# A change to a kernel

A Trainium2 kernel in raw Bass for eight cores. Each change is traced through the code before it is run; then its result is given, and at the end why.

## The inputs

From the reference program:

~~~python
D_MODEL = 1024
BATCH = 8
SEQ = 2048
DEPTH = 1
DEC_BATCH = 128
DEC_SEQ = 1
PAST_LEN = 16384
PAGE_SIZE = 128
POOL_WINDOWS = (2, 4, 8, 16)
N_POOL_GROUPS = len(POOL_WINDOWS)
POOL_WIDTH = D_MODEL // 2
POOL_GROUP = POOL_WIDTH // N_POOL_GROUPS
POOL_STATE = max(POOL_WINDOWS) - 1
GMLP_WIDTH = D_MODEL // 2
N_GMLP_GROUPS = 4
GMLP_GROUP = GMLP_WIDTH // N_GMLP_GROUPS
CHUNK = 128
D_FF = -(-8 * D_MODEL // (3 * 256)) * 256
IN_WIDTH = POOL_WIDTH + 2 * GMLP_WIDTH + 2 * D_MODEL
EPS = 1e-6
kernel_name = "pool_gmlp_gated_hybrid_step"
def setup_inputs(seed: int = 0) -> dict:
    key = jax.random.key(seed)
    ks = jax.random.split(key, 20)
    f32 = jnp.float32
    def nrm(k, shape, scale):
        return jax.random.normal(k, shape, f32) * scale
    def gain(k, shape):
        return 1.0 + 0.02 * jax.random.normal(k, shape, f32)
    return {
        "x_prompt": nrm(ks[0], (BATCH, SEQ, D_MODEL), 1.0),
        "x_sample": nrm(ks[1], (DEC_BATCH, DEC_SEQ, D_MODEL), 1.0),
        "state_pool": nrm(ks[2], (DEPTH, DEC_BATCH, POOL_STATE, POOL_WIDTH), 1.0),
        "w_in": nrm(ks[3], (DEPTH, D_MODEL, IN_WIDTH), D_MODEL ** -0.5),
        "g_mix": gain(ks[4], (DEPTH, D_MODEL)),
        "w_pool": nrm(ks[5], (DEPTH, N_POOL_GROUPS, POOL_GROUP, POOL_GROUP), POOL_GROUP ** -0.5),
        "s_pool": gain(ks[6], (DEPTH, POOL_WIDTH)),
        "w_s": nrm(ks[7], (DEPTH, N_GMLP_GROUPS, CHUNK, CHUNK), CHUNK ** -0.5),
        "b_s": gain(ks[8], (DEPTH, N_GMLP_GROUPS, CHUNK)),
        "g_v": gain(ks[9], (DEPTH, GMLP_WIDTH)),
        "w_pool_out": nrm(ks[10], (DEPTH, POOL_WIDTH, D_MODEL), POOL_WIDTH ** -0.5),
        "w_gmlp_out": nrm(ks[11], (DEPTH, GMLP_WIDTH, D_MODEL), GMLP_WIDTH ** -0.5),
        "w_out": nrm(ks[12], (DEPTH, D_MODEL, D_MODEL), D_MODEL ** -0.5),
        "g_ffn": gain(ks[13], (DEPTH, D_MODEL)),
        "w_gate": nrm(ks[14], (DEPTH, D_MODEL, D_FF), D_MODEL ** -0.5),
        "w_up": nrm(ks[15], (DEPTH, D_MODEL, D_FF), D_MODEL ** -0.5),
        "w_down": nrm(ks[16], (DEPTH, D_FF, D_MODEL), D_FF ** -0.5),
        "g_final": gain(ks[17], (D_MODEL,)),
    }
~~~

## The kernel

This version passes the check below. Parts that the changes do not touch are left out, as marked.

~~~python
import numpy as np
from contextlib import ExitStack
import concourse.bass as bass
import concourse.mybir as mybir
from concourse.bass_utils import run_bass_kernel_spmd
F32 = mybir.dt.float32
BF16 = mybir.dt.bfloat16
AF = mybir.ActivationFunctionType
ALU = mybir.AluOpType
D = 1024
DFF = 2816
NF = DFF // 128
SEQ = 2048
NSMP = 16
NCORES = 8
TPS = 1024
NSUP = SEQ // TPS
TW = TPS + NSMP
EPS = 1e-6
NSLOT = 4
SLOT_ELEMS = 4096
NBANK = 8
ENGS = ('sp', 'pool', 'act', 'dve', 'pe')
class Prog:
    def __init__(self):
        self.streams = {e: [] for e in ENGS}
        self.seq = {e: 0 for e in ENGS}
        self.waited = {e: {} for e in ENGS}
        self.lw = {}
        self.rd = {}
        self.dcnt = {}
    def _deps(self, eng, reads, writes):
        deps = []
        for r in reads:
            t = self.lw.get(r)
            if t is not None:
                deps.append(t)
        for w in writes:
            t = self.lw.get(w)
            if t is not None:
                deps.append(t)
            deps.extend(self.rd.get(w, ()))
        need = {}
        for (sk, val, peng) in deps:
            if peng == 'pe' and eng == 'pe':
                continue
            if self.waited[eng].get(sk, 0) >= val:
                continue
            if need.get(sk, 0) < val:
                need[sk] = val
        for sk, val in need.items():
            self.waited[eng][sk] = val
        return list(need.items())
    def _commit(self, tok, reads, writes):
        for r in reads:
            self.rd.setdefault(r, []).append(tok)
        for w in writes:
            self.lw[w] = tok
            self.rd[w] = []
    def op(self, eng, fn, reads=(), writes=()):
        waits = self._deps(eng, reads, writes)
        self.seq[eng] += 1
        sk = 'E_' + eng
        tok = (sk, self.seq[eng], eng)
        self._commit(tok, reads, writes)
        self.streams[eng].append((waits, fn, sk, 1))
        return tok
    def dma(self, q, fn, sk, reads=(), writes=()):
        waits = self._deps(q, reads, writes)
        self.dcnt[sk] = self.dcnt.get(sk, 0) + 16
        tok = (sk, self.dcnt[sk], None)
        self._commit(tok, reads, writes)
        self.streams[q].append((waits, fn, sk, 16))
        return tok
    def wait_all(self, eng, sks):
        waits = [(sk, self.dcnt[sk]) for sk in sks if self.dcnt.get(sk, 0) > 0]
        self.streams[eng].append((waits, None, None, 0))
    def sem_keys(self):
        keys = ['E_' + e for e in ('pool', 'act', 'dve', 'pe')]
        keys += sorted(self.dcnt.keys())
        return keys
    def run(self, eng, e, sems):
        for (waits, fn, sk, inc) in self.streams[eng]:
            for (wk, val) in waits:
                e.wait_ge(sems[wk], val)
            if fn is None:
                continue
            ins = fn(e)
            ins.then_inc(sems[sk], inc)
def build_nc():
    nc = bass.Bass("TRN2", target_bir_lowering=False)
    def din(name, shape):
        return nc.dram_tensor(name, list(shape), F32, kind="ExternalInput").ap()
    def dout(name, shape):
        return nc.dram_tensor(name, list(shape), F32, kind="ExternalOutput").ap()
    xp = din("xp", [SEQ, D])
    xs = din("xs", [NSMP, D])
    st = din("st", [NSMP * 15, 512])
    w_in = din("w_in", [D, 3584])
    g_mix = din("g_mix", [1, D])
    w_pool = din("w_pool", [4, 128, 128])
    s_pool = din("s_pool", [1, 512])
    w_s = din("w_s", [4, 128, 128])
    b_s = din("b_s", [1, 512])
    g_v = din("g_v", [1, 512])
    w_po = din("w_po", [512, D])
    w_go = din("w_go", [512, D])
    w_out = din("w_out", [D, D])
    g_ffn = din("g_ffn", [1, D])
    w_gate = din("w_gate", [D, DFF])
    w_up = din("w_up", [D, DFF])
    w_down = din("w_down", [DFF, D])
    g_fin = din("g_fin", [1, D])
    c_ident = din("c_ident", [128, 128])
    c_mask = din("c_mask", [128, 128])
    c_invcnt = din("c_invcnt", [128, 64])
    c_sel = din("c_sel", [120, 128])
    yp = dout("yp", [SEQ, D])
    ys = dout("ys", [NSMP, D])
    npp = dout("npp", [15, 512])
    nps = dout("nps", [NSMP, 15, 512])
    nvs = dout("nvs", [NSMP, 512])
    win_v = w_in.rearrange("(k p) m -> p k m", p=128)
    wpo_v = w_po.rearrange("(k p) m -> p k m", p=128)
    wgo_v = w_go.rearrange("(k p) m -> p k m", p=128)
    wout_v = w_out.rearrange("(k p) m -> p k m", p=128)
    wgate_v = w_gate.rearrange("(k p) m -> p k m", p=128)
    wup_v = w_up.rearrange("(k p) m -> p k m", p=128)
    wdown_v = w_down.rearrange("(f p) m -> p f m", p=128)
    st3 = st.rearrange("(b k) c -> b k c", k=15)
    es = ExitStack()
    with es:
        def sb(name, shape, dt):
            return es.enter_context(nc.sbuf_tensor(name, list(shape), dt))
        def ps(name, shape, dt):
            return es.enter_context(nc.psum_tensor(name, list(shape), dt))
        xbuf = sb("xbuf", [128, 9, D], F32)
        hT = sb("hT", [128, 8, TW], BF16)
        ovl = sb("ovl", [128, 25408], BF16)
        AB = sb("AB", [128, 2, 16 + TPS], F32)
        shr = sb("shr", [128, 2 * (16 + TPS)], F32)
# ... lines 142 to 146 left out
        AB_RES = [('ab', a_, k_) for a_ in range(2) for k_ in ('h', 0, 1, 2)]
        SHR_RES = ['t1', 't2'] + [('gab', a_, b_) for a_ in range(2) for b_ in range(2)]
        xstage_res = [AB_RES, AB_RES, SHR_RES, SHR_RES]
        ring = sb("ring", [128, NSLOT, SLOT_ELEMS], BF16)
        gmix_rep = sb("gmix_rep", [128, D], F32)
        gffn_rep = sb("gffn_rep", [128, D], F32)
        gfin_rep = sb("gfin_rep", [128, D], F32)
        gv_rep = sb("gv_rep", [128, 512], F32)
        ident_f = sb("ident_f", [128, 128], F32)
        ident_b = sb("ident_b", [128, 128], BF16)
        mask_f = sb("mask_f", [128, 128], F32)
        invcnt = sb("invcnt", [128, 4, 16], F32)
        sel = sb("sel", [120, 2, 4, 16], F32)
        stb = sb("stb", [120, 2, 512], F32)
        spT = sb("spT", [128, 4], F32)
        w00rep = sb("w00rep", [128, 4], F32)
        b0rep = sb("b0rep", [128, 4], F32)
        wpool_b = sb("wpool_b", [128, 4, 128], BF16)
        ws_nat = sb("ws_nat", [128, 4, 128], BF16)
        wsT = sb("wsT", [128, 4, 128], BF16)
        bs_rep = sb("bs_rep", [128, 4, 128], BF16)
        mhalf = sb("mhalf", [128, 1], F32)
        NCOL = 96
        ss = sb("ss", [128, NCOL], F32)
        ms = sb("ms", [128, NCOL], F32)
        rs = sb("rs", [128, NCOL], F32)
        halo = sb("halo", [128, 4, 16], F32)
        aTs = sb("aTs", [128, 4, 16], F32)
        stmp = sb("stmp", [128, 16], F32)
        tmp16 = sb("tmp16", [128, 16], F32)
        hb = sb("hb", [128, 2, D], BF16)
        junk = sb("junk", [128, 2, D], BF16)
        ftmp = sb("ftmp", [128, 2, 512], F32)
        gab = shr[:, 0:2048].rearrange("p (a b c) -> p a b c", a=2, b=2)
        vout = sb("vout", [16, 512], F32)
        nppbuf = sb("nppbuf", [16, 512], F32)
        npsbuf = sb("npsbuf", [16, 512], F32)
        o = 0
        pooled = ovl[:, o:o + 4 * TW].rearrange("p (g t) -> p g t", g=4); o += 4 * TW
        paT = ovl[:, o:o + 4 * TW].rearrange("p (g t) -> p g t", g=4); o += 4 * TW
        vtok = ovl[:, o:o + 9 * 512].rearrange("p (n c) -> p n c", n=9); o += 9 * 512
        sgT = ovl[:, o:o + 4 * TW].rearrange("p (g t) -> p g t", g=4); o += 4 * TW
        mergedT = ovl[:, o:o + 8 * TW].rearrange("p (g t) -> p g t", g=8); o += 8 * TW
        assert o <= 25408
        actT = ovl[:, 0:NF * TW].rearrange("p (f t) -> p f t", f=NF)
        PS = [ps("ps%d" % i, [128, 512], F32) for i in range(NBANK)]
        PSB = [p[:, :].bitcast(BF16).rearrange("p (k t) -> p k t", k=8) for p in PS]
        P = Prog()
        state = {'bank': 0, 'col': 0, 'hb': 0, 'ft': 0, 'ga': 0, 'cp': 0, 'jk': 0, 'yb': 0}
        held = set()
        def bank():
            while True:
                b = state['bank']
                state['bank'] = (b + 1) % NBANK
                if b not in held:
                    return b
        def newcol():
            c = state['col']
            state['col'] += 1
            assert c < NCOL
            return c
        def nxt(key, n):
            v = state[key]
            state[key] = (v + 1) % n
            return v
        def slot_view(slot, off, k, m):
            return ring[:, slot, off:off + k * m].rearrange("p (k m) -> p k m", k=k)
        blocks = []
        carry = {}
        for s in range(NSUP):
            for cb in (2, 0, 1):
                blocks.append([(0, 8, 512, win_v[:, :, cb * 512:(cb + 1) * 512])])
            for q in range(4):
                blocks.append([(0, 8, 256, win_v[:, :, 1536 + q * 256:1536 + (q + 1) * 256]),
                               (2048, 8, 256, win_v[:, :, 2560 + q * 256:2560 + (q + 1) * 256])])
                blocks.append([(0, 4, 256, wpo_v[:, :, q * 256:(q + 1) * 256]),
                               (1024, 4, 256, wgo_v[:, :, q * 256:(q + 1) * 256])])
            for half in range(2):
                blocks.append([(0, 8, 512, wout_v[:, :, half * 512:(half + 1) * 512])])
            for j in range(NF // 2):
                blocks.append([(0, 8, 256, wgate_v[:, :, j * 256:(j + 1) * 256]),
                               (2048, 8, 256, wup_v[:, :, j * 256:(j + 1) * 256])])
            for (f0, nf) in ((0, 6), (6, 8), (14, 8)):
                for half in range(2):
                    blocks.append([(0, nf, 512, wdown_v[:, f0:f0 + nf, half * 512:(half + 1) * 512])])
        rstate = {'issued': 0, 'next': 0}
        def ring_issue(j):
            slot = j % NSLOT
            for pi, (off, k, m, src) in enumerate(blocks[j]):
                dst = slot_view(slot, off, k, m)
                P.dma('pool',
                      (lambda e, dst=dst, src=src: e.dma_start(out=dst, in_=src)),
                      'w%d' % slot, reads=(), writes=[('ring', slot, pi)])
            fin = ('w%d' % slot, P.dcnt['w%d' % slot], None)
            for pi in range(len(blocks[j])):
                P.lw[('ring', slot, pi)] = fin
            rstate['issued'] = j + 1
        def ring_next():
            j = rstate['next']
            rstate['next'] += 1
            assert j < rstate['issued']
            slot = j % NSLOT
            return j, slot, [('ring', slot, 0), ('ring', slot, 1)]
        def ring_release(j):
            if j + NSLOT < len(blocks):
                assert rstate['issued'] == j + NSLOT
                ring_issue(j + NSLOT)
        cres = []
        def cdma(q, dst, src, res, noncontig=False, own=None):
            def fn(e, dst=dst, src=src):
                if noncontig:
                    with nc.allow_non_contiguous_dma(reason="tiny constant"):
                        return e.dma_start(out=dst, in_=src)
                return e.dma_start(out=dst, in_=src)
            if own is not None:
                P.dma(q, fn, own, reads=(), writes=[res])
                return
            sk = {'sp': 'cst', 'act': 'csta', 'pool': 'cstp'}[q]
            P.dma(q, fn, sk, reads=(), writes=[res])
            cres.append((sk, res))
        def xload(sidx, slot):
            R = 128 if slot < 8 else NSMP
            src = xp[sidx * TPS + slot * 128:sidx * TPS + (slot + 1) * 128, :] if slot < 8 else xs[:, :]
            P.dma('sp', (lambda e: e.dma_start(out=xbuf[:R, slot, :], in_=src)),
                  'x%d' % slot, reads=(), writes=[('x', slot, 0), ('x', slot, 1)])
        cdma('act', gmix_rep[:, :], g_mix[0:1, :].partition_broadcast(128), 'gmix', own='c_gmix')
        for slot in range(4):
            xload(0, slot)
        cdma('pool', ident_b[:, :], c_ident[:, :], 'ident_b', own='c_idb')
        for slot in range(4, 9):
            xload(0, slot)
        cdma('act', ident_f[:, :], c_ident[:, :], 'ident_f')
        cdma('act', mask_f[:, :], c_mask[:, :], 'mask_f')
        cdma('act', invcnt[:, :, :], c_invcnt.rearrange("p (g t) -> p g t", g=4), 'invcnt')
        cdma('act', sel[:, :, :, :], c_sel.rearrange("p (h g t) -> p h g t", h=2, g=4), 'sel')
        cdma('act', stb[:, 0, :], st[0:120, :], 'stb')
        cdma('act', stb[:, 1, :], st[120:240, :], 'stb1')
        cdma('sp', spT[:, :], s_pool.rearrange("o (g p) -> p (o g)", p=128), 'spT', True)
        cdma('sp', gv_rep[:, :], g_v[0:1, :].partition_broadcast(128), 'gv')
        cdma('sp', w00rep[:, :], w_s[:, 0, 0:1].rearrange("g o -> o g").partition_broadcast(128), 'w00', True)
        cdma('sp', b0rep[:, :], b_s.rearrange("o (g i) -> o g i", g=4)[:, :, 0].partition_broadcast(128), 'b0', True)
        def late_pool_consts():
            cdma('pool', wpool_b[:, :, :], w_pool.rearrange("g c d -> c g d"), 'wpool', own='c_wpool')
            cdma('pool', ws_nat[:, :, :], w_s.rearrange("g i j -> i g j"), 'ws_nat', own='c_wsnat')
            cdma('pool', bs_rep[:, :, :].rearrange("p g i -> p (g i)"), b_s[0:1, :].partition_broadcast(128),
                 'bs_rep', own='c_bsrep')
            for j in range(1, NSLOT):
                ring_issue(j)
        cdma('sp', gffn_rep[:, :], g_ffn[0:1, :].partition_broadcast(128), 'gffn')
        cdma('sp', gfin_rep[:, :], g_fin[0:1, :].partition_broadcast(128), 'gfin')
        for (sk, res) in cres:
            P.lw[res] = (sk, P.dcnt[sk], None)
        ring_issue(0)
        P.dma('sp', lambda e: e.dma_start(out=nps[:, 0:14, :], in_=st3[:, 1:15, :]), 'omisc')
        P.op('dve', lambda e: e.memset(ss[:, :], 0.0), writes=[('ss', c) for c in range(NCOL)])
        P.op('dve', lambda e: e.memset(mhalf[:, :], -0.5), writes=['mhalf'])
        def mm_group(out, lhs_fn, rhs_fn, n):
            def fn(e):
                ins = None
                for i in range(n):
                    ins = e.matmul(out=out, lhsT=lhs_fn(i), rhs=rhs_fn(i), start=(i == 0), stop=(i == n - 1))
                return ins
            return fn
        def rstd_stages(src_ap, R, width, src_res):
            k = newcol()
            def st_sq():
                ji = nxt('jk', 2)
                P.op('act', lambda e: e.activation(out=junk[:R, ji, 0:width], in_=src_ap, func=AF.Square,
                                                   accum_out=ss[:R, k:k + 1]),
                     reads=list(src_res), writes=[('ss', k), ('junk', ji)])
            def st_rs():
                P.op('dve', lambda e: e.tensor_scalar(out=ms[:R, k:k + 1], in0=ss[:R, k:k + 1],
                                                      scalar1=1.0 / width, scalar2=EPS,
                                                      op0=ALU.mult, op1=ALU.add),
                     reads=[('ss', k)], writes=[('ms', k)])
                P.op('pool', lambda e: e.tensor_tensor(out=rs[:R, k:k + 1], in0=ms[:R, k:k + 1],
                                                       in1=mhalf[:R, 0:1], op=ALU.pow),
                     reads=[('ms', k), 'mhalf'], writes=[('rs', k)])
            return k, st_sq, st_rs
        def rstd_chain(src_ap, R, width, src_res):
            k, a, b = rstd_stages(src_ap, R, width, src_res)
            a()
            b()
            return k
        def norm_stages(slot, R, col0, grep, gres, copy_eng=None, src=None, src_res=None):
            xres = [('x', slot, 0), ('x', slot, 1)] if src_res is None else list(src_res)
            xsrc = xbuf[:R, slot, :] if src is None else src
            k, st_sq, st_rs = rstd_stages(xsrc, R, D, xres)
            box = {}
            def st_h():
                hi = nxt('hb', 2)
                box['hi'] = hi
                P.op('dve', lambda e: e.scalar_tensor_tensor(out=hb[:R, hi, :], in0=xsrc,
                                                             scalar=rs[:R, k:k + 1], in1=grep[:R, :],
                                                             op0=ALU.mult, op1=ALU.mult),
                     reads=xres + [('rs', k), gres], writes=[('hb', hi)])
            def st_tr():
                hi = box['hi']
                b = bank()
                def trf(e):
                    ins = None
                    for kc in range(8):
                        ins = e.transpose(out=PSB[b][:, kc, :R], in_=hb[:R, hi, kc * 128:(kc + 1) * 128],
                                          identity=ident_b[:R, :R])
                    return ins
                P.op('pe', trf, reads=[('hb', hi), 'ident_b'], writes=[('ps', b)])
                src = PSB[b][:, :, :R]
                dst = hT[:, :, col0:col0 + R]
                ce = copy_eng if copy_eng is not None else 'act'
                if ce == 'act':
                    P.op('act', lambda e: e.activation(out=dst, in_=src, func=AF.Copy),
                         writes=[('hT', slot, 0), ('hT', slot, 1), ('ps', b)])
                else:
                    P.op('dve', lambda e: e.tensor_copy(out=dst, in_=src),
                         writes=[('hT', slot, 0), ('hT', slot, 1), ('ps', b)])
            return [st_sq, st_rs, st_h, st_tr]
        def pipeline(steps, lags):
            n = len(steps)
            for i in range(n + max(lags)):
                for si in range(len(lags)):
                    t = i - lags[si]
                    if 0 <= t < n:
                        steps[t][si]()
        def hT_res(tl):
            r = []
            for t in tl:
                r += [('hT', t, 0), ('hT', t, 1)]
            return r
        def ws_prep():
            wb_ = bank()
            def ws_tr(e):
                ins = None
                for g in range(4):
                    ins = e.transpose(out=PSB[wb_][:, g, :], in_=ws_nat[:, g, :], identity=ident_b[:, :])
                return ins
            P.op('pe', ws_tr, reads=['ws_nat', 'ident_b'], writes=[('ps', wb_)])
            for g in range(4):
                P.op('dve', lambda e, g=g: e.tensor_tensor(out=wsT[:, g, :], in0=PSB[wb_][:, g, :], in1=mask_f[:, :],
                                                           op=ALU.mult),
                     reads=['mask_f'], writes=[('wsT', g), ('ps', wb_)])
        for s in range(NSUP):
# ... lines 388 to 396 left out
            wv = slot_view(cslot, 0, 8, 512)
            def c_tile(slot, R, col0, wv=wv, cres_=cres_):
                b = bank()
                P.op('pe', mm_group(PS[b][:R, :],
                                    lambda i, col0=col0, R=R: hT[:, i, col0:col0 + R],
                                    lambda i, wv=wv: wv[:, i, :], 8),
                     reads=cres_ + hT_res([slot]), writes=[('ps', b)])
                fi = nxt('ft', 2)
                P.op('act', lambda e, b=b, fi=fi, R=R: e.activation(out=ftmp[:R, fi, :], in_=PS[b][:R, :],
                                                                   func=AF.Gelu_apprx_tanh),
                     reads=[], writes=[('ftmp', fi), ('ps', b)])
                k = rstd_chain(ftmp[:R, fi, :], R, 512, [('ftmp', fi)])
                if slot < 8:
                    P.op('dve', lambda e, fi=fi, R=R, k=k, slot=slot: e.scalar_tensor_tensor(
                        out=vtok[:R, slot, :], in0=ftmp[:R, fi, :], scalar=rs[:R, k:k + 1], in1=gv_rep[:R, :],
                        op0=ALU.mult, op1=ALU.mult),
                         reads=[('ftmp', fi), ('rs', k), 'gv'], writes=[('vtok', slot)])
                else:
                    P.op('dve', lambda e, fi=fi, R=R, k=k: e.scalar_tensor_tensor(
                        out=vout[:R, :], in0=ftmp[:R, fi, :], scalar=rs[:R, k:k + 1], in1=gv_rep[:R, :],
                        op0=ALU.mult, op1=ALU.mult),
                         reads=[('ftmp', fi), ('rs', k), 'gv'], writes=['vout'])
                    P.op('dve', lambda e, R=R, slot=slot: e.tensor_copy(out=vtok[:R, slot, :], in_=vout[:R, :]),
                         reads=['vout'], writes=[('vtok', slot)])
                    P.dma('sp', lambda e: e.dma_start(out=nvs[:, :], in_=vout[:NSMP, :]), 'omisc', reads=['vout'])
            if s == 0:
                pipeline([norm_stages(slot, R, col0, gmix_rep, 'gmix') for (slot, R, col0) in tts],
                         [0, 1, 2, 3])
                late_pool_consts()
            if s == 0:
                for (slot, R, col0) in tts:
                    c_tile(slot, R, col0)
                ws_prep()
            else:
                nsd = carry['nsd45']
                for c_ in (0, 1):
                    c_tile(*tts[c_])
                for t_ in (6, 7):
                    nsd[t_][3]()
                for (slot, R, col0) in tts[2:]:
                    c_tile(slot, R, col0)
            ring_release(cj)
            bj, bslot, bres = ring_next()
            wv = slot_view(bslot, 0, 8, 512)
            b4_list = []
            deferred_ops = []
            npp_pending = []
            for g in range(4):
# ... lines 445 to 449 left out
                else:
                    P.op('dve', lambda e, ai=ai, g=g: e.tensor_copy(out=AB[:, ai, 0:16], in_=halo[:, g, :]),
                         reads=[('halo', g)], writes=[('ab', ai, 'h')])
                for ci, (c0, W, tl) in enumerate(nts):
                    b = bank()
                    P.op('pe', mm_group(PS[b][:, :W],
                                        lambda i, g=g, wv=wv: wv[:, i, g * 128:(g + 1) * 128],
                                        lambda i, c0=c0, W=W: hT[:, i, c0:c0 + W], 8),
                         reads=bres + hT_res(tl), writes=[('ps', b)])
                    Wp = min(W, TPS - c0)
                    P.op('act', lambda e, b=b, ai=ai, c0=c0, W=Wp: e.activation(
                        out=AB[:, ai, 16 + c0:16 + c0 + W], in_=PS[b][:, :W], func=AF.Copy),
                         reads=[], writes=[('ab', ai, ci), ('ps', b)])
                    if Wp < W:
                        P.op('act', lambda e, b=b, g=g, Wp=Wp, W=W: e.activation(
                            out=aTs[:, g, :], in_=PS[b][:, Wp:W], func=AF.Copy),
                             reads=[], writes=[('aTs', g), ('ps', b)])
                while npp_pending:
                    npp_pending.pop(0)()
                def pool_chain(g=g, w=w, ai=ai, abres=abres, defer=False):
                    def OP(*a_, **k_):
                        if defer:
                            deferred_ops.append(lambda: P.op(*a_, **k_))
                        else:
                            P.op(*a_, **k_)
                    L = TPS
                    A = AB[:, ai, :]
                    OP('dve', lambda e, A=A: e.tensor_tensor(out=t1[:, 1:16 + L], in0=A[:, 1:16 + L],
                                                               in1=A[:, 0:15 + L], op=ALU.add),
                         reads=abres, writes=['t1'])
                    if g >= 1:
                        OP('dve', lambda e: e.tensor_tensor(out=t2[:, 3:16 + L], in0=t1[:, 3:16 + L],
                                                              in1=t1[:, 1:14 + L], op=ALU.add),
                             reads=['t1'], writes=['t2'])
                    if g >= 2:
# ... lines 485 to 508 left out
                        def npp_ops(A=A, g=g, abres=abres):
                            b = bank()
                            P.op('pe', lambda e: e.transpose(out=PS[b][:15, 0:128], in_=A[:, L + 1:L + 16],
                                                             identity=ident_f[:, :]),
                                 reads=abres + ['ident_f'], writes=[('ps', b)])
                            P.op('act', lambda e: e.activation(out=nppbuf[:15, g * 128:(g + 1) * 128],
                                                               in_=PS[b][:15, 0:128], func=AF.Copy),
                                 reads=[], writes=[('nppbuf', g), ('ps', b)])
# ... lines 517 to 553 left out
                def atr(e, b=b):
                    ins = None
                    for g in range(4):
                        ins = e.transpose(out=PS[b][:NSMP, g * 128:(g + 1) * 128], in_=aTs[:, g, :],
                                          identity=ident_f[:, :])
                    return ins
# ... lines 560 to 581 left out
                    def spat(e, bS=bS, g=g, ptl=ptl):
                        ins = None
                        for j, tslot in enumerate(ptl):
                            ins = e.matmul(out=PS[bS][:, j * 128:(j + 1) * 128],
                                           lhsT=vtok[:, tslot, g * 128:(g + 1) * 128], rhs=wsT[:, g, :],
                                           start=True, stop=True)
                        return ins
# ... lines 589 to 622 left out
            for q in range(4):
# ... lines 624 to 629 left out
                for dl in range(2):
                    d = 2 * q + dl
                    for (c0, W, tl) in nts:
# ... lines 633 to 648 left out
                        P.op('pe', mm_group(PS[bP][:, :W],
                                            lambda i, dl=dl, pow_=pow_: pow_[:, i, dl * 128:(dl + 1) * 128],
                                            lambda i, c0=c0, W=W: paT[:, i, c0:c0 + W], 4),
                             reads=fres + [('paT', gg, c0) for gg in range(4)], writes=[('ps', bP)])
                        P.op('dve', lambda e, bP=bP, gi=gi, W=W: e.tensor_tensor(
                            out=gab[:, gi, 0, :W], in0=gab[:, gi, 0, :W], in1=PS[bP][:, :W], op=ALU.mult),
                             reads=[('gab', gi, 0)], writes=[('gab', gi, 0), ('ps', bP)])
                        P.op('pe', mm_group(PS[bQ][:, :W],
                                            lambda i, dl=dl, gow=gow: gow[:, i, dl * 128:(dl + 1) * 128],
                                            lambda i, c0=c0, W=W: sgT[:, i, c0:c0 + W], 4),
                             reads=fres + [('sgT', gg, c0) for gg in range(4)], writes=[('ps', bQ)])
                        P.op('dve', lambda e, bQ=bQ, gi=gi, W=W: e.tensor_tensor(
                            out=gab[:, gi, 1, :W], in0=gab[:, gi, 1, :W], in1=PS[bQ][:, :W], op=ALU.mult),
                             reads=[('gab', gi, 1)], writes=[('gab', gi, 1), ('ps', bQ)])
                        P.op('dve', lambda e, gi=gi, d=d, c0=c0, W=W: e.tensor_tensor(
                            out=mergedT[:, d, c0:c0 + W], in0=gab[:, gi, 0, :W], in1=gab[:, gi, 1, :W], op=ALU.add),
                             reads=[('gab', gi, 0), ('gab', gi, 1)], writes=[('mergedT', d, c0)])
                ring_release(ej)
                ring_release(fj)
            def h_mm(gw, uw, hres, fl, c0, W, tl):
                bG = bank(); bU = bank()
                P.op('pe', mm_group(PS[bG][:, :W],
                                    lambda i: gw[:, i, fl * 128:(fl + 1) * 128],
                                    lambda i: hT[:, i, c0:c0 + W], 8),
                     reads=hres + hT_res(tl), writes=[('ps', bG)])
                P.op('pe', mm_group(PS[bU][:, :W],
                                    lambda i: uw[:, i, fl * 128:(fl + 1) * 128],
                                    lambda i: hT[:, i, c0:c0 + W], 8),
                     reads=hres + hT_res(tl), writes=[('ps', bU)])
                return bG, bU
            def h_evac(f, c0, W, bG, bU):
                fi = nxt('ft', 2)
                P.op('act', lambda e: e.activation(out=ftmp[:, fi, :W], in_=PS[bG][:, :W], func=AF.Silu),
                     reads=[], writes=[('ftmp', fi), ('ps', bG)])
                P.op('dve', lambda e: e.tensor_tensor(
                    out=actT[:, f, c0:c0 + W], in0=ftmp[:, fi, :W], in1=PS[bU][:, :W], op=ALU.mult),
                     reads=[('ftmp', fi)], writes=[('actT', f, c0), ('ps', bU)])
# ... lines 686 to 694 left out
            for (slot, R, col0) in tts:
                def st_mm(slot=slot, R=R, col0=col0):
                    c0n = chunk_of[slot]
                    for half in range(2):
# ... lines 699 to 707 left out
                ns = norm_stages(slot, R, col0, gffn_rep, 'gffn', copy_eng='act')
                def st0(st_mm=st_mm, sq=ns[0]):
                    st_mm()
                    sq()
# ... lines 712 to 744 left out
            for bk, (f0, nf) in enumerate(fgroups[:2]):
                for half in range(2):
# ... lines 747 to 755 left out
                    for (slot, R, col0) in tts:
                        def st_mm(slot=slot, R=R, col0=col0, wv=wv, ires=ires, half=half, f0=f0, nf=nf):
                            c0n = chunk_of[slot]
                            b = bank()
# ... lines 760 to 788 left out
            for (slot, R, col0) in (tts[4:] + tts[:4]):
                def st_mm(slot=slot, R=R, col0=col0, f0=f0, nf=nf, wvs_=wvs_, iress=iress):
                    c0n = chunk_of[slot]
                    for half in range(2):
# ... lines 793 to 804 left out
                def st0(st_mm=st_mm, st_sq=st_sq):
                    st_mm()
                    st_sq()
# ... lines 808 to 845 left out
            ring_release(ij1)
        P.wait_all('sp', ['o0', 'o1', 'o2', 'o3', 'o4', 'omisc'])
        sems = {}
        for key in P.sem_keys():
            sems[key] = es.enter_context(nc.semaphore(key))
        with nc.Block() as block:
            @block.sync
            def _(e):
                P.run('sp', e, sems)
            @block.gpsimd
            def _(e):
                P.run('pool', e, sems)
            @block.scalar
            def _(e):
                P.run('act', e, sems)
            @block.vector
            def _(e):
                P.run('dve', e, sems)
            @block.tensor
            def _(e):
                P.run('pe', e, sems)
    return nc
def _consts():
    ident = np.eye(128, dtype=np.float32)
    mask = np.triu(np.ones((128, 128), dtype=np.float32))
    invcnt = np.zeros((128, 4, 16), dtype=np.float32)
    sel = np.zeros((120, 2, 4, 16), dtype=np.float32)
    for g in range(4):
        w = 2 ** (g + 1)
        for t in range(16):
            invcnt[:, g, t] = 1.0 / min(w, t + 1)
        for bl in range(8):
            for k in range(15):
                if k >= 16 - w:
                    for h in range(2):
                        sel[bl * 15 + k, h, g, 8 * h + bl] = 1.0 / w
    return ident, mask, invcnt.reshape(128, 64), sel.reshape(120, 128)
_NC_CACHE = {}
def kernel(x_prompt, x_sample, state_pool, w_in, g_mix, w_pool, s_pool, w_s, b_s, g_v,
           w_pool_out, w_gmlp_out, w_out, g_ffn, w_gate, w_up, w_down, g_final):
    f = lambda a: np.ascontiguousarray(np.asarray(a, dtype=np.float32))
    if 'nc' not in _NC_CACHE:
        _NC_CACHE['nc'] = build_nc()
    nc = _NC_CACHE['nc']
    ident, mask, invcnt, sel = _consts()
    x_prompt = f(x_prompt); x_sample = f(x_sample); state_pool = f(state_pool)
    shared = {
        "w_in": f(w_in)[0], "g_mix": f(g_mix).reshape(1, D), "w_pool": f(w_pool)[0],
        "s_pool": f(s_pool).reshape(1, 512), "w_s": f(w_s)[0], "b_s": f(b_s).reshape(1, 512),
        "g_v": f(g_v).reshape(1, 512), "w_po": f(w_pool_out)[0], "w_go": f(w_gmlp_out)[0],
        "w_out": f(w_out)[0], "g_ffn": f(g_ffn).reshape(1, D), "w_gate": f(w_gate)[0],
        "w_up": f(w_up)[0], "w_down": f(w_down)[0], "g_fin": f(g_final).reshape(1, D),
        "c_ident": ident, "c_mask": mask, "c_invcnt": invcnt, "c_sel": sel,
    }
    in_maps = []
    for c in range(NCORES):
        m = dict(shared)
        m["xp"] = x_prompt[c]
        m["xs"] = np.ascontiguousarray(x_sample[c * NSMP:(c + 1) * NSMP, 0, :])
        m["st"] = np.ascontiguousarray(state_pool[0, c * NSMP:(c + 1) * NSMP].reshape(NSMP * 15, 512))
        in_maps.append(m)
    res = run_bass_kernel_spmd(nc, in_maps, core_ids=list(range(NCORES)))
    rr = res.results
    y_prompt = np.stack([rr[c]["yp"] for c in range(NCORES)], axis=0).astype(np.float32)
    y_sample = np.concatenate([rr[c]["ys"] for c in range(NCORES)], axis=0).reshape(128, 1, D).astype(np.float32)
    new_pool_prompt = np.stack([rr[c]["npp"] for c in range(NCORES)], axis=0)[None].astype(np.float32)
    new_pool_sample = np.concatenate([rr[c]["nps"] for c in range(NCORES)], axis=0)[None].astype(np.float32)
    new_v_sample = np.concatenate([rr[c]["nvs"] for c in range(NCORES)], axis=0).reshape(1, 128, 1, 512).astype(np.float32)
    return (y_prompt, y_sample, new_pool_prompt, new_pool_sample, new_v_sample)
~~~

## The check

Each version is built for the chip and then run in the instruction-level simulator with its race detector on. The run must end, and the outputs must be finite and agree with the reference within bounds. A version can fail by a data race, a semaphore race, a deadlock, NaN or inf, wrong values, a read of memory that it has not written, or a refusal by the build. The simulator fills memory that was never written with NaN and refuses most reads of bytes that still belong to an earlier tile.

## Change 1, to the kernel above

~~~diff
--- before.py
+++ after.py
@@ -21,6 +21,23 @@
 SLOT_ELEMS = 4096
 NBANK = 8
 ENGS = ('sp', 'pool', 'act', 'dve', 'pe')
+def _wblocks():
+    out = []
+    for cb in (2, 0, 1):
+        out.append([('w_in', 8, cb * 512, 512)])
+    for q in range(4):
+        out.append([('w_in', 8, 1536 + q * 256, 256), ('w_in', 8, 2560 + q * 256, 256)])
+        out.append([('w_po', 4, q * 256, 256), ('w_go', 4, q * 256, 256)])
+    for half in range(2):
+        out.append([('w_out', 8, half * 512, 512)])
+    for j in range(NF // 2):
+        out.append([('w_gate', 8, j * 256, 256), ('w_up', 8, j * 256, 256)])
+    for (f0, nf) in ((0, 6), (6, 8), (14, 8)):
+        for half in range(2):
+            out.append([('w_down%d' % f0, nf, half * 512, 512)])
+    return out
+WBLOCKS = _wblocks()
+WTOT = 128 * sum(k * m for blk in WBLOCKS for (_, k, _, m) in blk)
 class Prog:
     def __init__(self):
         self.streams = {e: [] for e in ENGS}
@@ -96,20 +113,14 @@
     xp = din("xp", [SEQ, D])
     xs = din("xs", [NSMP, D])
     st = din("st", [NSMP * 15, 512])
-    w_in = din("w_in", [D, 3584])
+    wpk = din("wpk", [1, WTOT])
     g_mix = din("g_mix", [1, D])
     w_pool = din("w_pool", [4, 128, 128])
     s_pool = din("s_pool", [1, 512])
     w_s = din("w_s", [4, 128, 128])
     b_s = din("b_s", [1, 512])
     g_v = din("g_v", [1, 512])
-    w_po = din("w_po", [512, D])
-    w_go = din("w_go", [512, D])
-    w_out = din("w_out", [D, D])
     g_ffn = din("g_ffn", [1, D])
-    w_gate = din("w_gate", [D, DFF])
-    w_up = din("w_up", [D, DFF])
-    w_down = din("w_down", [DFF, D])
     g_fin = din("g_fin", [1, D])
     c_ident = din("c_ident", [128, 128])
     c_mask = din("c_mask", [128, 128])
@@ -120,13 +131,6 @@
     npp = dout("npp", [15, 512])
     nps = dout("nps", [NSMP, 15, 512])
     nvs = dout("nvs", [NSMP, 512])
-    win_v = w_in.rearrange("(k p) m -> p k m", p=128)
-    wpo_v = w_po.rearrange("(k p) m -> p k m", p=128)
-    wgo_v = w_go.rearrange("(k p) m -> p k m", p=128)
-    wout_v = w_out.rearrange("(k p) m -> p k m", p=128)
-    wgate_v = w_gate.rearrange("(k p) m -> p k m", p=128)
-    wup_v = w_up.rearrange("(k p) m -> p k m", p=128)
-    wdown_v = w_down.rearrange("(f p) m -> p f m", p=128)
     st3 = st.rearrange("(b k) c -> b k c", k=15)
     es = ExitStack()
     with es:
@@ -188,6 +192,7 @@
         sgT = ovl[:, o:o + 4 * TW].rearrange("p (g t) -> p g t", g=4); o += 4 * TW
         mergedT = ovl[:, o:o + 8 * TW].rearrange("p (g t) -> p g t", g=8); o += 8 * TW
         assert o <= 25408
+        vg = ovl[:, 12 * TW + 9 * 512:12 * TW + 9 * 512 + 8 * 1024].bitcast(F32).rearrange("p (n c) -> p n c", n=8)
         actT = ovl[:, 0:NF * TW].rearrange("p (f t) -> p f t", f=NF)
         PS = [ps("ps%d" % i, [128, 512], F32) for i in range(NBANK)]
         PSB = [p[:, :].bitcast(BF16).rearrange("p (k t) -> p k t", k=8) for p in PS]
@@ -211,35 +216,23 @@
             return v
         def slot_view(slot, off, k, m):
             return ring[:, slot, off:off + k * m].rearrange("p (k m) -> p k m", k=k)
-        blocks = []
+        offs = []
+        o_ = 0
+        for blk in WBLOCKS:
+            e_ = sum(k * m for (_, k, _, m) in blk)
+            offs.append((o_, e_))
+            o_ += 128 * e_
+        blocks = offs * NSUP
         carry = {}
-        for s in range(NSUP):
-            for cb in (2, 0, 1):
-                blocks.append([(0, 8, 512, win_v[:, :, cb * 512:(cb + 1) * 512])])
-            for q in range(4):
-                blocks.append([(0, 8, 256, win_v[:, :, 1536 + q * 256:1536 + (q + 1) * 256]),
-                               (2048, 8, 256, win_v[:, :, 2560 + q * 256:2560 + (q + 1) * 256])])
-                blocks.append([(0, 4, 256, wpo_v[:, :, q * 256:(q + 1) * 256]),
-                               (1024, 4, 256, wgo_v[:, :, q * 256:(q + 1) * 256])])
-            for half in range(2):
-                blocks.append([(0, 8, 512, wout_v[:, :, half * 512:(half + 1) * 512])])
-            for j in range(NF // 2):
-                blocks.append([(0, 8, 256, wgate_v[:, :, j * 256:(j + 1) * 256]),
-                               (2048, 8, 256, wup_v[:, :, j * 256:(j + 1) * 256])])
-            for (f0, nf) in ((0, 6), (6, 8), (14, 8)):
-                for half in range(2):
-                    blocks.append([(0, nf, 512, wdown_v[:, f0:f0 + nf, half * 512:(half + 1) * 512])])
         rstate = {'issued': 0, 'next': 0}
         def ring_issue(j):
             slot = j % NSLOT
-            for pi, (off, k, m, src) in enumerate(blocks[j]):
-                dst = slot_view(slot, off, k, m)
-                P.dma('pool',
-                      (lambda e, dst=dst, src=src: e.dma_start(out=dst, in_=src)),
-                      'w%d' % slot, reads=(), writes=[('ring', slot, pi)])
-            fin = ('w%d' % slot, P.dcnt['w%d' % slot], None)
-            for pi in range(len(blocks[j])):
-                P.lw[('ring', slot, pi)] = fin
+            off, ne = blocks[j]
+            dst = ring[:, slot, 0:ne]
+            src = wpk[0:1, off:off + 128 * ne].rearrange("o (p e) -> (o p) e", p=128)
+            P.dma('pool',
+                  (lambda e, dst=dst, src=src: e.dma_start(out=dst, in_=src, max_dma_last_dim=8192)),
+                  'w%d' % slot, reads=(), writes=[('ring', slot, 0), ('ring', slot, 1)])
             rstate['issued'] = j + 1
         def ring_next():
             j = rstate['next']
@@ -270,36 +263,35 @@
             P.dma('sp', (lambda e: e.dma_start(out=xbuf[:R, slot, :], in_=src)),
                   'x%d' % slot, reads=(), writes=[('x', slot, 0), ('x', slot, 1)])
         cdma('act', gmix_rep[:, :], g_mix[0:1, :].partition_broadcast(128), 'gmix', own='c_gmix')
-        for slot in range(4):
+        for slot in range(9):
             xload(0, slot)
         cdma('pool', ident_b[:, :], c_ident[:, :], 'ident_b', own='c_idb')
-        for slot in range(4, 9):
-            xload(0, slot)
-        cdma('act', ident_f[:, :], c_ident[:, :], 'ident_f')
-        cdma('act', mask_f[:, :], c_mask[:, :], 'mask_f')
-        cdma('act', invcnt[:, :, :], c_invcnt.rearrange("p (g t) -> p g t", g=4), 'invcnt')
-        cdma('act', sel[:, :, :, :], c_sel.rearrange("p (h g t) -> p h g t", h=2, g=4), 'sel')
-        cdma('act', stb[:, 0, :], st[0:120, :], 'stb')
-        cdma('act', stb[:, 1, :], st[120:240, :], 'stb1')
-        cdma('sp', spT[:, :], s_pool.rearrange("o (g p) -> p (o g)", p=128), 'spT', True)
-        cdma('sp', gv_rep[:, :], g_v[0:1, :].partition_broadcast(128), 'gv')
-        cdma('sp', w00rep[:, :], w_s[:, 0, 0:1].rearrange("g o -> o g").partition_broadcast(128), 'w00', True)
-        cdma('sp', b0rep[:, :], b_s.rearrange("o (g i) -> o g i", g=4)[:, :, 0].partition_broadcast(128), 'b0', True)
+        ring_issue(0)
         def late_pool_consts():
+            cdma('pool', ws_nat[:, :, :], w_s.rearrange("g i j -> i g j"), 'ws_nat', own='c_wsnat')
+            ring_issue(1)
             cdma('pool', wpool_b[:, :, :], w_pool.rearrange("g c d -> c g d"), 'wpool', own='c_wpool')
-            cdma('pool', ws_nat[:, :, :], w_s.rearrange("g i j -> i g j"), 'ws_nat', own='c_wsnat')
             cdma('pool', bs_rep[:, :, :].rearrange("p g i -> p (g i)"), b_s[0:1, :].partition_broadcast(128),
                  'bs_rep', own='c_bsrep')
-            for j in range(1, NSLOT):
+            for j in range(2, NSLOT):
                 ring_issue(j)
-        cdma('sp', gffn_rep[:, :], g_ffn[0:1, :].partition_broadcast(128), 'gffn')
-        cdma('sp', gfin_rep[:, :], g_fin[0:1, :].partition_broadcast(128), 'gfin')
-        for (sk, res) in cres:
-            P.lw[res] = (sk, P.dcnt[sk], None)
-        ring_issue(0)
+        cdma('sp', gv_rep[:, :], g_v[0:1, :].partition_broadcast(128), 'gv', own='c_gv')
+        cdma('sp', mask_f[:, :], c_mask[:, :], 'mask_f', own='c_mask')
+        cdma('sp', invcnt[:, :, :], c_invcnt.rearrange("p (g t) -> p g t", g=4), 'invcnt', own='c_inv')
+        cdma('sp', sel[:, :, :, :], c_sel.rearrange("p (h g t) -> p h g t", h=2, g=4), 'sel', own='c_sel')
+        cdma('sp', stb[:, 0, :], st[0:120, :], 'stb', own='c_stb0')
+        cdma('sp', stb[:, 1, :], st[120:240, :], 'stb1', own='c_stb1')
+        cdma('sp', ident_f[:, :], c_ident[:, :], 'ident_f', own='c_idf')
+        cdma('sp', spT[:, :], s_pool.rearrange("o (g p) -> p (o g)", p=128), 'spT', True, own='c_sp')
+        cdma('sp', w00rep[:, :], w_s[:, 0, 0:1].rearrange("g o -> o g").partition_broadcast(128), 'w00', True, own='c_w00')
+        cdma('sp', b0rep[:, :], b_s.rearrange("o (g i) -> o g i", g=4)[:, :, 0].partition_broadcast(128), 'b0', True, own='c_b0')
+        cdma('sp', gffn_rep[:, :], g_ffn[0:1, :].partition_broadcast(128), 'gffn', own='c_gffn')
+        cdma('sp', gfin_rep[:, :], g_fin[0:1, :].partition_broadcast(128), 'gfin', own='c_gfin')
         P.dma('sp', lambda e: e.dma_start(out=nps[:, 0:14, :], in_=st3[:, 1:15, :]), 'omisc')
+        P.op('dve', lambda e: e.memset(mhalf[:, :], -0.5), writes=['mhalf'])
+        P.op('act', lambda e: e.activation(out=tmp16[:, 0:1], in_=mhalf[:, 0:1], func=AF.Gelu_apprx_tanh),
+             reads=['mhalf'], writes=['tmp16'])
         P.op('dve', lambda e: e.memset(ss[:, :], 0.0), writes=[('ss', c) for c in range(NCOL)])
-        P.op('dve', lambda e: e.memset(mhalf[:, :], -0.5), writes=['mhalf'])
         def mm_group(out, lhs_fn, rhs_fn, n):
             def fn(e):
                 ins = None
@@ -419,14 +411,62 @@
                     P.op('dve', lambda e, R=R, slot=slot: e.tensor_copy(out=vtok[:R, slot, :], in_=vout[:R, :]),
                          reads=['vout'], writes=[('vtok', slot)])
                     P.dma('sp', lambda e: e.dma_start(out=nvs[:, :], in_=vout[:NSMP, :]), 'omisc', reads=['vout'])
+            v_sq, v_rest = [], []
             if s == 0:
-                pipeline([norm_stages(slot, R, col0, gmix_rep, 'gmix') for (slot, R, col0) in tts],
-                         [0, 1, 2, 3])
-                late_pool_consts()
-            if s == 0:
-                for (slot, R, col0) in tts:
-                    c_tile(slot, R, col0)
-                ws_prep()
+                kv = [newcol() for _ in range(9)]
+                def v_src(slot, R):
+                    return (vg[:, slot, :], ('vg', slot)) if slot < 8 else (ftmp[:R, 0, :], ('ftmp', 0))
+                def head_stages(slot, R, col0):
+                    ns = norm_stages(slot, R, col0, gmix_rep, 'gmix', copy_eng=('dve' if slot % 2 else 'act'))
+                    vs, vres = v_src(slot, R)
+                    def st_c():
+                        b = bank()
+                        P.op('pe', mm_group(PS[b][:R, :], lambda i: hT[:, i, col0:col0 + R],
+                                            lambda i: wv[:, i, :], 8),
+                             reads=cres_ + hT_res([slot]), writes=[('ps', b)])
+                        P.op('act', lambda e: e.activation(out=vs, in_=PS[b][:R, :], func=AF.Gelu_apprx_tanh),
+                             reads=[], writes=[vres, ('ps', b)])
+                    def sq():
+                        ji = nxt('jk', 2)
+                        P.op('act', lambda e: e.activation(out=junk[:R, ji, 0:512], in_=vs, func=AF.Square,
+                                                           accum_out=ss[:R, kv[slot]:kv[slot] + 1]),
+                             reads=[vres], writes=[('ss', kv[slot]), ('junk', ji)])
+                    v_sq.append(sq)
+                    return ns + [st_c]
+                def v_tail(lo, hi):
+                    ka, kb = kv[lo], kv[hi - 1] + 1
+                    P.op('dve', lambda e: e.tensor_scalar(out=ms[:, ka:kb], in0=ss[:, ka:kb], scalar1=1.0 / 512,
+                                                          scalar2=EPS, op0=ALU.mult, op1=ALU.add),
+                         reads=[('ss', k_) for k_ in range(ka, kb)], writes=[('ms', k_) for k_ in range(ka, kb)])
+                    P.op('pool', lambda e: e.tensor_tensor(out=rs[:, ka:kb], in0=ms[:, ka:kb],
+                                                           in1=mhalf[:, 0:1].to_broadcast([128, kb - ka]), op=ALU.pow),
+                         reads=[('ms', k_) for k_ in range(ka, kb)] + ['mhalf'],
+                         writes=[('rs', k_) for k_ in range(ka, kb)])
+                    for slot in range(lo, hi):
+                        k = kv[slot]
+                        if slot < 8:
+                            P.op('pool', lambda e, slot=slot, k=k: e.scalar_tensor_tensor(
+                                out=vtok[:, slot, :], in0=vg[:, slot, :], scalar=rs[:, k:k + 1], in1=gv_rep[:, :],
+                                op0=ALU.mult, op1=ALU.mult),
+                                 reads=[('vg', slot), ('rs', k), 'gv'], writes=[('vtok', slot)])
+                        else:
+                            P.op('pool', lambda e, k=k: e.scalar_tensor_tensor(
+                                out=vout[:, :], in0=ftmp[:NSMP, 0, :], scalar=rs[:NSMP, k:k + 1], in1=gv_rep[:NSMP, :],
+                                op0=ALU.mult, op1=ALU.mult),
+                                 reads=[('ftmp', 0), ('rs', k), 'gv'], writes=['vout'])
+                            P.op('pool', lambda e: e.tensor_copy(out=vtok[:NSMP, 8, :], in_=vout[:, :]),
+                                 reads=['vout'], writes=[('vtok', 8)])
+                            P.dma('sp', lambda e: e.dma_start(out=nvs[:, :], in_=vout[:, :]), 'omisc', reads=['vout'])
+                hsteps = [head_stages(slot, R, col0) for (slot, R, col0) in tts]
+                lags = [0, 0, 1, 2, 3]
+                for i_ in range(len(hsteps) + 3):
+                    for si_ in (0, 1, 2, 4, 3):
+                        t_ = i_ - lags[si_]
+                        if 0 <= t_ < len(hsteps):
+                            hsteps[t_][si_]()
+                    if i_ == 2:
+                        late_pool_consts()
+                v_rest = [(3, lambda: v_tail(0, 4)), (8, lambda: v_tail(4, 9)), (9, ws_prep)]
             else:
                 nsd = carry['nsd45']
                 for c_ in (0, 1):
@@ -464,6 +504,12 @@
                         P.op('act', lambda e, b=b, g=g, Wp=Wp, W=W: e.activation(
                             out=aTs[:, g, :], in_=PS[b][:, Wp:W], func=AF.Copy),
                              reads=[], writes=[('aTs', g), ('ps', b)])
+                    it_ = g * len(nts) + ci
+                    if it_ < len(v_sq):
+                        v_sq[it_]()
+                    for (at_, fn_) in v_rest:
+                        if at_ == it_:
+                            fn_()
                 while npp_pending:
                     npp_pending.pop(0)()
                 def pool_chain(g=g, w=w, ai=ai, abres=abres, defer=False):
@@ -662,7 +708,8 @@
                              reads=[('gab', gi, 1)], writes=[('gab', gi, 1), ('ps', bQ)])
                         P.op('dve', lambda e, gi=gi, d=d, c0=c0, W=W: e.tensor_tensor(
                             out=mergedT[:, d, c0:c0 + W], in0=gab[:, gi, 0, :W], in1=gab[:, gi, 1, :W], op=ALU.add),
-                             reads=[('gab', gi, 0), ('gab', gi, 1)], writes=[('mergedT', d, c0)])
+                             reads=[('gab', gi, 0), ('gab', gi, 1)],
+                             writes=[('mergedT', d, c0)] + ([('vg', t_) for t_ in range(8)] if s == 0 else []))
                 ring_release(ej)
                 ring_release(fj)
             def h_mm(gw, uw, hres, fl, c0, W, tl):
@@ -889,12 +936,18 @@
     nc = _NC_CACHE['nc']
     ident, mask, invcnt, sel = _consts()
     x_prompt = f(x_prompt); x_sample = f(x_sample); state_pool = f(state_pool)
+    wd = f(w_down)[0]
+    mats = {"w_in": f(w_in)[0], "w_po": f(w_pool_out)[0], "w_go": f(w_gmlp_out)[0], "w_out": f(w_out)[0],
+            "w_gate": f(w_gate)[0], "w_up": f(w_up)[0],
+            "w_down0": wd[0:768], "w_down6": wd[768:1792], "w_down14": wd[1792:2816]}
+    packed = np.concatenate([
+        np.concatenate([mats[n][:, c:c + m].reshape(k, 128, m).transpose(1, 0, 2).reshape(128, k * m)
+                        for (n, k, c, m) in blk], axis=1).reshape(-1)
+        for blk in WBLOCKS]).reshape(1, WTOT)
     shared = {
-        "w_in": f(w_in)[0], "g_mix": f(g_mix).reshape(1, D), "w_pool": f(w_pool)[0],
+        "wpk": packed, "g_mix": f(g_mix).reshape(1, D), "w_pool": f(w_pool)[0],
         "s_pool": f(s_pool).reshape(1, 512), "w_s": f(w_s)[0], "b_s": f(b_s).reshape(1, 512),
-        "g_v": f(g_v).reshape(1, 512), "w_po": f(w_pool_out)[0], "w_go": f(w_gmlp_out)[0],
-        "w_out": f(w_out)[0], "g_ffn": f(g_ffn).reshape(1, D), "w_gate": f(w_gate)[0],
-        "w_up": f(w_up)[0], "w_down": f(w_down)[0], "g_fin": f(g_final).reshape(1, D),
+        "g_v": f(g_v).reshape(1, 512), "g_ffn": f(g_ffn).reshape(1, D), "g_fin": f(g_final).reshape(1, D),
         "c_ident": ident, "c_mask": mask, "c_invcnt": invcnt, "c_sel": sel,
     }
     in_maps = []
~~~

### Trace

1. The diff in order.
- `_wblocks`, `WBLOCKS`, `WTOT`: weights described as 30 blocks and packed on the host.
- `wpk` replaces seven DRAM inputs.
- `vg`: fp32 view in `ovl` from element 12*TW+9*512.
- `blocks = offs * NSUP`; `ring_issue` becomes one DMA per slot on `w0`..`w3`.
- Constants: most get their own semaphore on sp; `ring_issue(0)` moves up; `late_pool_consts` is reordered.
- A Gelu warm-up writes `tmp16`; memsets swap order.
- Head at s=0: `head_stages`, `v_tail`, and a five-stage loop replace `pipeline` and `c_tile`.
- In the g loop: `v_sq` and `v_rest` run by `it_`.
- The merged op writes `('vg', t_)` too. The host packs the weights.

2. Does the packing match what the views expect? Block 0 is w_in, k=8, c=1024, m=512: the host makes [128, 4096] with row p holding k outer, m inner, as `slot_view(slot, 0, 8, 512)` reads it. A gate/up block joins two [128, 2048] halves, at offsets 0 and 2048. A po/go block has 1024+1024, at 0 and 1024. `w_down0` has k=6, so 3072 elements and `ne` = 3072. The offset advances by 128*e_, and the source is viewed with p=128. The last block (w_down14) ends at WTOT. Block counts: 3+8+2+11+6 = 30, doubled to 60. The two ring resources are written under one token with the full count, so readers of either wait for the one DMA. Packing closes.

3. Does `vg` collide? TW = 1040, so the start is 12480+4608 = 17088, which is where `mergedT` starts. Length 8192 ends at 25280, below 25408. The byte offset 34176 is a multiple of 4. `sgT` ends at 17088, `vtok` at 12928. The first writers of `mergedT` at s=0 name every `('vg', t_)`, so they wait for the pool readers recorded in `rd`. No collision.

4. Who writes the statistics that `v_tail` reads? `ss` is memset over all columns and all 128 partitions, resource `('ss', c)`. Slot 8 writes only 16 rows of its column, and the other rows hold 0, so `ms` there is EPS and pow gives a finite number. With `ka:kb` = kv[0]..kv[3]+1, the `kv` columns are consecutive because `newcol` is called nine times in a row. At `it_` = 3, `v_sq[3]` has been recorded before `v_tail(0, 4)`. At `it_` = 8 the same holds for `v_sq[8]`, assuming three chunks in `nts`, which matches the `('ab', a_, k_)` list 0, 1, 2; its definition is left out. Slot 8's value lies in `ftmp` 0 until `it_` 8; the printed g loop allocates no `ft` index in between. `gpsimd` is given only SBUF operands. This closes.

5. Semaphores: each moved constant has a dedicated key, so the token is its own 16. `c_wpool`, `c_wsnat`, `c_bsrep` keep theirs. Dropping the `cres` fix-up loses nothing, since that list is now empty. The warm-up reads `mhalf` after its memset under that name.

6. Now the new matmul in `head_stages`. `st_c` passes `lambda i: wv[:, i, :]` to `mm_group`. When is `wv` looked up? `mm_group` returns `fn`, and `fn` calls `rhs_fn(i)` only when executed. `P.op` merely appends `fn` to `self.streams[eng]`. The call `ins = fn(e)` is in `P.run`, reached inside `nc.Block()` after both supers are recorded. The removed path used `c_tile`, whose `wv=wv` default and `lambda i, wv=wv:` froze the view. `head_stages(slot, R, col0)` has no such parameter, and `wv` is a local of `build_nc`, shared through a closure cell. Its names `slot`, `R`, `col0`, `vs` are the function's own, and so are safe; `wv` is not.

7. What is `wv` by then? In the printed code it is rebound right after: `wv = slot_view(bslot, 0, 8, 512)`, block 1, slot 1. It must be rebound also in the down loop, where `st_mm(... wv=wv ...)` takes it as a default; the assignment itself is left out. Following block numbers at s=1: base 30, down blocks 54 to 59. `fgroups[:2]` takes 54, 55 (nf 6) and 56, 57 (nf 8). The last is 57, slot 57%4 = 1. The last group uses `wvs_`. So the final view is slot 1, 8 by 512; even if the hidden line differs, nothing printed leaves it at block 0's slot.

8. What do the nine c matmuls wait for? `cres_ + hT_res([slot])` was evaluated at record time and names ring slot 0, token (`w0`, 16). No wait on `w1` goes with them. Recorded order: i_=0,1,2 run the norm stages, then `late_pool_consts()` issues `ws_nat` and `ring_issue(1)` on pool; at i_=3, `st_c` for slot 0 is recorded on pe. The DMA into slot 1 has `reads=()` and no prior reader or writer of `('ring', 1, ·)`, so it carries no wait on pe. PE has no wait on `w1` until block 1's matmuls, after all nine.

9. Can something indirect order the two? PE waits on dve/act for `hT`, and these follow the pool pow results. Tiles 0 to 2 have pows before the DMA issue. A later tile's pow (slot 3 on) follows the issue of that DMA in the pool stream, but issue is not completion: the Trainium skill's page "DMA: Bandwidth & Descriptors" says only the full 16 on the semaphore means the data has landed. So at least the slot 0 tile's read of `ring[:, 1, ...]` is unordered against the DMA write, in both directions: the read can precede the landing, or overlap it.

10. Consequences. If the read comes first, the bytes were never written and are NaN in the simulator; if the data has landed, the product uses w_in columns 0:512 in place of 1024:1536, so `nvs` and the gating branch are wrong. Either outcome depends on timing; the missing order does not.

11. Remaining places briefly: `ws_prep` at `it_` 9 takes its own bank and reads `ws_nat` under `c_wsnat`; the `mergedT` op freezes its names. Neither adds a fault.

12. Weighing: the late-bound `wv` makes PE read slot 1 while only slot 0 is waited for. The conflict with the `w1` DMA exists on every schedule, and a race detector should report it first. A read of unwritten ring bytes is the next likeliest, and wrong values come behind both. The forecast is a data race on ring slot 1.

Verdict before the run: it fails with a data race (chance of passing: 4 in 100).

### Result

The version was refused by the build.

~~~text
ValueError: I-174: Engine Pool is invalid for TensorScalarPtr instruction. Must be DVE. A scalar_tensor_tensor runs only on the Vector engine (DVE), and the compiler refuses the program. Use nc.vector.scalar_tensor_tensor
  line 902, in build_nc: @block.gpsimd
  line 904, in _: P.run('pool', e, sems)
  line 105, in run: ins = fn(e)
  line 448, in <lambda>: P.op('pool', lambda e, slot=slot, k=k: e.scalar_tensor_tensor(
~~~

## Trying a fix

The message refuses `scalar_tensor_tensor` on Pool: it is built as TensorScalarPtr, which must be DVE. `v_tail` records it with `P.op('pool', ...)`, and `P.run('pool', e, sems)` calls the lambda with the Pool engine. Line 448 is the `vtok` form for slots 0 to 7. The `vout` form for slot 8 has the same slip. The removed `c_tile` path used 'dve' for both. Both need the Vector engine; `P.op` then derives the wait for `rs` from Pool. The `tensor_copy` may stay on Pool. Steps 6 to 9 of the trace also hold: the refusal came before any run, so the late-bound `wv` is still a fault. It needs freezing when `head_stages` is defined, where `wv` is still the block 0 view, or the nine matmuls read slot 1 without a wait.

~~~diff
--- before.py
+++ after.py
@@ -417,5 +417,5 @@
                 def v_src(slot, R):
                     return (vg[:, slot, :], ('vg', slot)) if slot < 8 else (ftmp[:R, 0, :], ('ftmp', 0))
-                def head_stages(slot, R, col0):
+                def head_stages(slot, R, col0, wv=wv):
                     ns = norm_stages(slot, R, col0, gmix_rep, 'gmix', copy_eng=('dve' if slot % 2 else 'act'))
                     vs, vres = v_src(slot, R)
@@ -446,10 +446,10 @@
                         k = kv[slot]
                         if slot < 8:
-                            P.op('pool', lambda e, slot=slot, k=k: e.scalar_tensor_tensor(
+                            P.op('dve', lambda e, slot=slot, k=k: e.scalar_tensor_tensor(
                                 out=vtok[:, slot, :], in0=vg[:, slot, :], scalar=rs[:, k:k + 1], in1=gv_rep[:, :],
                                 op0=ALU.mult, op1=ALU.mult),
                                  reads=[('vg', slot), ('rs', k), 'gv'], writes=[('vtok', slot)])
                         else:
-                            P.op('pool', lambda e, k=k: e.scalar_tensor_tensor(
+                            P.op('dve', lambda e, k=k: e.scalar_tensor_tensor(
                                 out=vout[:, :], in0=ftmp[:NSMP, 0, :], scalar=rs[:NSMP, k:k + 1], in1=gv_rep[:NSMP, :],
                                 op0=ALU.mult, op1=ALU.mult),
~~~

Both refused forms go to DVE, and the nine matmuls read slot 0 under the wait they already carry. The new waits form no cycle: DVE records the `ms` op first, Pool raises `rs` from it, and DVE then reads `rs`. Readers of `vg` stay recorded, so the first `mergedT` write still waits. The act, dve and pe streams were not yet built when the refusal came, and left-out lines may use `ftmp` or `vtok` early; those are the remaining risks. Chance of passing: 85 in 100.

The patched version passed the check.

The run confirms that the build accepts both calls on DVE and that no second fault shows; the patched version was not run on a chip. The patch cures the fault for the check. It gives up Pool doing the nine products by `rs` and `gv_rep`; the `pow` and the `tensor_copy` stay there. No run tested the `wv=wv` hunk alone, so the race of steps 6 to 9 is read from the code and not proven by a result.

## Why change 1 failed

The deciding rule comes from the build's message: this instruction belongs to one engine, wherever its operands lie. In the kernel before the change, both calls in `c_tile` were recorded with `P.op('dve', ...)`, and that choice protected them. The late-bound `wv` has its own rule: a Python closure reads a variable when it is called, so a view used by a stored function has to be frozen while it still names the slot waited for.

On a chip. The build refuses this version, so no program exists and nothing reaches a chip.

The trace in hindsight. Step 4 went wrong. It closed the Pool work with "`gpsimd` is given only SBUF operands", which tests the memory but not whether Pool has the instruction. It did not quote `e.scalar_tensor_tensor`. Every other printed use of that call, in `st_h` and in `c_tile`, is on `'dve'`, and that difference should have opened the question.

Step 12 ranked a data race as met first. A race needs a built program, and the Pool stream is refused before the tensor block is emitted.

The reading of `wv` in steps 6 to 9 holds in the code, and the counts recheck: 30 blocks, down blocks 54 to 59, and 57 % 4 = 1. Its outcome in the failing version was not run. The patched version does not have it, since `head_stages` takes `wv=wv`.

To carry over. When a change moves an operation to another engine, check that the engine accepts that very instruction, as well as where its operands live. Settle build refusals before ranking a race that only a built program can show.
